# A change to a kernel

A Trainium2 kernel in raw Bass. Each change is traced through the code before it is run; then its result is given, and at the end why.

## The inputs

From the reference program:

~~~python
D_MODEL = 1024
BATCH = 1
SEQ = 1024
DEPTH = 1
DEC_BATCH = 8
DEC_SEQ = 8
PAST_LEN = 2048
PAGE_SIZE = 128
H_ATT = 8
DH_ATT = 64
H_IDX = 8
D_IDX = 64
TOPK_MAX = 256
Q_BLOCK = 128
LRU_W = 512
LRU_BLOCKS = 8
LRU_BS = LRU_W // LRU_BLOCKS
CONV_W = 4
LRU_C = 8.0
H_MEM = 4
DH_MEM = 128
N_MEM = 256
D_FF = 2816
N_BRANCH = 3
EPS = 1e-6
IN_SIZES = (H_ATT * DH_ATT, H_ATT * DH_ATT, H_ATT * DH_ATT, H_IDX * D_IDX, D_IDX, H_IDX,
            LRU_W, LRU_W, H_MEM * DH_MEM, N_BRANCH * D_MODEL)
D_IN = sum(IN_SIZES)
kernel_name = "hybrid_dsa_rglru_memxattn_macaron_step"
~~~

The reference program's inputs, by name, type and shape:

~~~text
x_prompt: float32 [1, 1024, 1024]
x_sample: float32 [8, 8, 1024]
cache_k: float32 [1, 160, 128, 8, 64]
cache_v: float32 [1, 160, 128, 8, 64]
cache_kidx: float32 [1, 160, 128, 64]
page_table: int32 [8, 16]
cache_mem_k: float32 [1, 8, 256, 4, 128]
cache_mem_v: float32 [1, 8, 256, 4, 128]
state_conv: float32 [1, 8, 3, 512]
state_h: float32 [1, 8, 512]
mem_prompt: float32 [1, 256, 1024]
norm_ffn1_g: float32 [1, 1024]
w_ffn1_in: float32 [1, 1024, 5632]
w_ffn1_out: float32 [1, 2816, 1024]
norm_mix_g: float32 [1, 1024]
w_in: float32 [1, 1024, 6728]
q_norm_g: float32 [1, 64]
k_norm_g: float32 [1, 64]
w_attn_o: float32 [1, 512, 1024]
conv_w: float32 [1, 4, 512]
conv_b: float32 [1, 512]
lru_wa: float32 [1, 8, 64, 64]
lru_ba: float32 [1, 512]
lru_wi: float32 [1, 8, 64, 64]
lru_bi: float32 [1, 512]
lru_lambda: float32 [1, 512]
w_lru_o: float32 [1, 512, 1024]
norm_mem_g: float32 [1, 1024]
w_mem_kv: float32 [1, 1024, 1024]
mem_q_norm_g: float32 [1, 128]
mem_k_norm_g: float32 [1, 128]
w_mem_o: float32 [1, 512, 1024]
w_out: float32 [1, 1024, 1024]
norm_ffn2_g: float32 [1, 1024]
w_ffn2_in: float32 [1, 1024, 5632]
w_ffn2_out: float32 [1, 2816, 1024]
~~~

## The kernel

This version passes the check below. Parts that the changes do not touch are left out, as marked.

~~~python
from contextlib import ExitStack, contextmanager
import numpy as np
import concourse.bass as bass
from concourse import mybir
F32 = mybir.dt.float32
F32R = mybir.dt.float32r
BF16 = mybir.dt.bfloat16
I32 = mybir.dt.int32
ALU = mybir.AluOpType
ACT = mybir.ActivationFunctionType
AX = mybir.AxisListType
P = 128
# ... lines 13 to 16 left out
NT = SEQ + NS
D = 1024
KT = D // P
# ... lines 20 to 29 left out
N_MEM = 256
# ... lines 31 to 36 left out
CH = [(0, 364), (364, 362), (726, 362)]
CW = 364
# ... lines 39 to 51 left out
    def at(self, name, shape, dt, offset):
        self.n += 1
        return self.nc.alloc_sbuf_tensor_at(f"{name}_{self.n}", shape, dt, offset=offset)
# ... lines 55 to 57 left out
    def sem(name):
        given.append(nc.alloc_semaphore(name=name))
        return given[-1]
# ... lines 61 to 63 left out
AT_H = 16512
AT_W = AT_H + 2 * KT * NT * 4
AT_C = AT_W + 9 * 4096
AT_X = AT_C + 4096
AT_A = AT_X + KT * NT * 4
# ... lines 69 to 72 left out
        for sem, value in job["needs"]:
# ... lines 74 to 76 left out
        at = 0
# ... lines 78 to 90 left out
        self.bank, self.x, self.chunks, self.gain, self.ones, self.hi, self.lo = bank, x, chunks, gain, ones, hi, lo
# ... lines 92 to 97 left out
        self.high, self.low, self.eps_set = sem(f"high{tag}"), sem(f"low{tag}"), sem(f"eps_set{tag}")
# ... lines 99 to 108 left out
        for c, (t0, w) in enumerate(self.chunks):
            act.activation(self.rs[:, t0:t0 + w], self.bank[c][:, 0:w], ACT.Sqrt, bias=self.eps[:, 0:1],
                           scale=1.0 / D).then_inc(self.rooted, 1)
        for n, t0, w, k in self.steps():
# ... lines 113 to 123 left out
        for n, t0, w, k in self.steps():
# ... lines 125 to 134 left out
        for n, t0, w, k in self.steps():
# ... lines 136 to 138 left out
def products(pe, out, w_hi, w_lo, a_hi, a_lo, ks, start, stop, flip=False):
    n = len(ks)
    for i, (kw, ka) in enumerate(ks):
        for j, (w, a) in enumerate(((w_hi, a_hi), (w_hi, a_lo), (w_lo, a_hi))):
            left, right = (a(ka), w(kw)) if flip else (w(kw), a(ka))
            mm = pe.matmul(out, left, right, start=(start and i == 0 and j == 0),
                           stop=(stop and i == n - 1 and j == 2))
    return mm
def ffn(nc, sem, mem, bank, norm, x, h_hi, h_lo, raw, w_hi, w_lo, w_in, w_out, tag):
# ... lines 148 to 152 left out
    loaded = [sem(f"unit_loaded{i}{tag}") for i in range(3)]
    high = sem(f"unit_high{tag}")
    low = sem(f"unit_low{tag}")
# ... lines 156 to 175 left out
    with nc.Block() as block:
        @block.sync
        def _(sp):
            with sp.Fori(0, G) as i:
                for u in range(6):
                    sp.wait_ge(low, i * 6 + u + 1)
                    dst = raw[:, u % 3, :]
                    dst = dst.rearrange("p (k n) -> p k n", k=KT) if u < 4 else \
                        dst.rearrange("p (a n) -> p a n", a=1)
                    sp.dma_start(dst, src(i, u)).then_inc(loaded[u % 3], 16)
        @block.gpsimd
        def _(pool):
            def low_part(i, u):
                pool.wait_ge(high, i * 6 + u + 1)
                pool.tensor_tensor(w_lo[:, u % 3, :], raw[:, u % 3, :], w_hi[:, u % 3, :].bitcast(F32),
                                   ALU.subtract).then_inc(low, 1)
            pool.sem_inc(low, RING)
            low_part(0, 0)
            low_part(0, 1)
            norm.on_pool(pool)
            with pool.Fori(0, G - 1) as i:
                for u in range(2, 6):
                    low_part(i, u)
                for u in range(2):
                    low_part(i + 1, u)
            for u in range(2, 6):
                low_part(G - 1, u)
# ... lines 203 to 235 left out
        def high_part(act, i, u, first=False):
            if u in (1, 2):
                act.wait_ge(out_ready, i * XC + XC)
            elif u in (3, 5):
                act.wait_ge(gate_ready, i * 6 + (3 if u == 3 else 6))
            elif u == 4:
                act.wait_ge(up_ready, i * 6 + 3)
            elif not first:
                act.wait_ge(up_ready, i * 6)
            act.wait_ge(loaded[u % 3], i * 32 + 16 * (u // 3 + 1))
            act.copy(w_hi[:, u % 3, :], raw[:, u % 3, :]).then_inc(high, 1)
# ... lines 247 to 262 left out
        def _(act):
            act.sem_inc(silu_done, RING)
            norm.squares(act)
            high_part(act, 0, 0, True)
            high_part(act, 0, 1)
            norm.roots(act)
            with act.Fori(0, G - 1) as i:
                act_round(act, i, False)
            act_round(act, G - 1, True)
# ... lines 272 to 303 left out
def decoder_step(nc, I, O):
    ctx = ExitStack()
    with ctx:
        mem = Memory(nc)
        bank_t = ctx.enter_context(nc.psum_tensor("bank", [P, 8, 512], F32))
        bank = [bank_t[:, b, :] for b in range(8)]
        h_hi = mem.at("h_hi", [P, KT, NT], F32R, AT_H)
        h_lo = mem.at("h_lo", [P, KT, NT], F32R, AT_H + KT * NT * 4)
        raw = mem.at("raw", [P, 3, 1024], F32, AT_W)
        w_hi = mem.at("w_hi", [P, 3, 1024], F32R, AT_W + 3 * 4096)
        w_lo = mem.at("w_lo", [P, 3, 1024], F32R, AT_W + 6 * 4096)
# ... lines 315 to 329 left out
        def dram(name, shape):
            return nc.dram_tensor(name, shape, F32, kind="Internal").ap()
        x_kept = dram("x_kept", (P, KT, NT))
        scratch = {name: dram(f"kept_{name}", (n, P, NT)) for name, n in
# ... lines 334 to 352 left out
        with phase(nc) as sem:
            mem_hi, mem_lo = memory_input(nc, sem, mem, bank, ident, ones, column, I)
            mk = MemoryKeys(sem, mem, bank, ident, ones, column, raw, w_hi, w_lo, mem_hi, mem_lo, mkT, mv, I, O)
            recurrence(nc, sem, mem, bank, ident, column, mk, I, O, scratch)
        with phase(nc) as sem:
            head_norms(nc, sem, mem, bank, ident, ones, ones_half, column, qT, kT, qmT, O, scratch)
        with phase(nc) as sem:
            attention(nc, sem, mem, bank, bank_t, ident, ident16, qT, kT, qmT, mkT, mv, bias, bias_s, rep, I, O)
        with phase(nc) as sem:
            merge(nc, sem, mem, bank, x, raw, w_hi, w_lo, qT, qmT, x_kept, I, scratch)
# ... lines 363 to 365 left out
def setup(nc, sem, mem, bank, x, ident, ones, ones_half, ident16, par, misc, I):
# ... lines 367 to 389 left out
    for t, (t0, w) in enumerate(TT):
        for half in range(2):
# ... lines 392 to 396 left out
    with nc.Block() as block:
        @block.sync
        def _(sp):
            for r, n, src in params:
                sp.dma_start(prow[r:r + n, :], src).then_inc(rows_loaded, 16)
            for name, key in (("gq", "q_norm_g"), ("gk", "k_norm_g")):
                for half in range(2):
                    sp.dma_start(prow[ROWS[name]:ROWS[name] + 1, half * DH:(half + 1) * DH],
                                 I[key]).then_inc(rows_loaded, 16)
        @block.gpsimd
        def _(pool):
            pool.memset(ident[:, :], 0.0).then_inc(cleared, 1)
            pool.memset(ident16[:, :], 0.0).then_inc(cleared, 1)
            pool.memset(ones[:, :], 1.0).then_inc(made, 1)
            pool.wait_ge(cleared, 2)
            for m in (ident, ident16):
                pool.affine_select(out=m[:, :], in_=m[:, :], compare_op=ALU.not_equal, fill=1.0, base=0,
                                   pattern=[[-1, P]], channel_multiplier=1).then_inc(made, 1)
            pool.memset(cb[:, :], 0.0).then_inc(cleared, 1)
            pool.memset(cb16[:, :], 0.0).then_inc(cleared, 1)
            pool.memset(b8[:, :], 1.0).then_inc(cleared, 1)
            pool.wait_ge(cleared, 5)
            for m, fill in ((cb, BARRED), (cb16, BIG)):
                pool.affine_select(out=m[:, :], in_=m[:, :], compare_op=ALU.is_ge, fill=fill, base=0,
                                   pattern=[[-1, P]], channel_multiplier=1)
            b8v = b8[:, :]
            pool.affine_select(out=b8v, in_=b8v, compare_op=ALU.is_ge, fill=0.0, base=0,
                               pattern=[[-8, DEC_B], [0, DEC_T]], channel_multiplier=1).then_inc(boxed, 1)
            pool.wait_ge(boxed, 1)
            pool.affine_select(out=b8v, in_=b8v, compare_op=ALU.is_ge, fill=0.0, base=7,
                               pattern=[[8, DEC_B], [0, DEC_T]], channel_multiplier=-1).then_inc(boxed, 1)
            pool.wait_ge(boxed, 2)
            pool.affine_select(out=u8[:, :], in_=b8v, compare_op=ALU.is_gt, fill=0.0, base=0,
                               pattern=[[1, NS]], channel_multiplier=-1).then_inc(boxed, 1)
        @block.tensor
        def _(pe):
            transposes_pe(pe, nc, jobs, ident, bank, None, evicted, turned)
        @block.scalar
        def _(act):
            for t, (t0, w) in enumerate(TT):
                act.dma_start(xin[0:w, t, :], x_rows[t] if t < 8 else s_rows).then_inc(x_loaded[t], 16)
            transposes_evict(act, act.copy, jobs, 0, bank, turned, evicted)
        @block.vector
        def _(dve):
            dve.memset(ones_half[:, :], 0.0).then_inc(zeroed, 1)
            dve.wait_ge(zeroed, 1)
            dve.memset(ones_half[0:DH, 0:DH], 1.0).then_inc(made, 1)
            dve.memset(ones_half[DH:P, DH:P], 1.0).then_inc(made, 1)
            dve.wait_ge(boxed, 3)
            dve.wait_ge(made, 5)
            dve.tensor_copy(misc["spread"][DH:DH + H, :].rearrange("p (h t) -> p h t", h=H),
                            ident[DH:DH + H, DH:DH + H].unsqueeze(2).to_broadcast([H, H, DEC_T]))
            dve.tensor_reduce(t8[:, :], ident[0:NS, 0:NS].rearrange("p (b t) -> p t b", b=DEC_B), AX.X, ALU.add)
            dve.tensor_reduce(cb8[:, :], u8[:, :].rearrange("p (b t) -> p t b", b=DEC_B), AX.X,
                              ALU.add).then_inc(zeroed, 1)
            dve.wait_ge(zeroed, 2)
            dve.tensor_scalar(cb8[:, :], cb8[:, :], BARRED, None, ALU.mult)
            transposes_evict(dve, dve.tensor_copy, jobs, 1, bank, turned, evicted)
# ... lines 455 to 466 left out
        def _(pe):
            transposes_pe(pe, nc, jobs, ident, bank, None, evicted, turned)
        @block.scalar
        def _(act):
            transposes_evict(act, act.copy, jobs, 0, bank, turned, evicted)
        @block.vector
        def _(dve):
            transposes_evict(dve, dve.tensor_copy, jobs, 1, bank, turned, evicted)
        @block.sync
        def _(sp):
            for t, (t0, w) in enumerate(TT):
                sp.wait_ge(evicted[0], t + 1)
                sp.wait_ge(evicted[1], t + 1)
                sp.dma_start(y_rows[t] if t < 8 else s_rows, rows[0:w, t, :]).then_inc(written, 16)
            sp.wait_ge(written, 16 * len(TT))
# ... lines 482 to 504 left out
def mixing_inputs(nc, sem, mem, bank, norm, x, x_kept, h_hi, h_lo, raw, w_hi, w_lo, ident, I, O, scratch, bias, bias_s, rep, misc):
# ... lines 506 to 511 left out
    N = len(units)
    first_free = [n for n, (kind, _, _) in enumerate(units) if kind not in ("kw", "qi")][0]
    staged = [n for n in range(N) if n >= first_free]
    at = AT_X
# ... lines 516 to 538 left out
    loaded = [sem(f"mix_loaded{i}") for i in range(3)]
    high, low = sem("mix_high"), sem("mix_low")
    ready = sem("mix_ready")
# ... lines 542 to 557 left out
        kind, j, _ = units[n]
# ... lines 559 to 573 left out
    with nc.Block() as block:
        @block.sync
        def _(sp):
            sp.dma_start(x_kept, x[:, :, :]).then_inc(kept, 16)
# ... lines 578 to 580 left out
            for n in range(N + 3):
                if n < N:
                    if n >= 3:
                        sp.wait_ge(low, n - 2)
                    sp.dma_start(raw[:, n % 3, :].rearrange("p (k c) -> p k c", k=KT),
                                 w_in[:, :, units[n][2]:units[n][2] + P]).then_inc(loaded[n % 3], 16)
# ... lines 587 to 611 left out
        def _(pool):
# ... lines 613 to 625 left out
            for n in range(N):
# ... lines 627 to 629 left out
                pool.wait_ge(high, n + 1)
                pool.tensor_tensor(w_lo[:, n % 3, :], raw[:, n % 3, :], w_hi[:, n % 3, :].bitcast(F32),
                                   ALU.subtract).then_inc(low, 1)
# ... lines 633 to 641 left out
        def _(pe):
# ... lines 643 to 711 left out
            for n, (kind, j, _) in enumerate(units):
                pe.wait_ge(low, n + 1)
                hi = lambda k, n=n: w_hi[:, n % 3, k * P:(k + 1) * P]
                lo = lambda k, n=n: w_lo[:, n % 3, k * P:(k + 1) * P]
                for c, (t0, w) in enumerate(CH):
                    q = 3 * n + c
                    if n == 0:
                        pe.wait_ge(norm.low, KT * (c + 1))
# ... lines 720 to 724 left out
                    mm.then_inc(ready, 1)
# ... lines 726 to 750 left out
        def _(act):
            def high_part(n):
                act.wait_ge(loaded[n % 3], 16 * (n // 3 + 1))
                if n >= 3:
                    act.wait_ge(ready, 3 * (n - 2))
                act.copy(w_hi[:, n % 3, :], raw[:, n % 3, :]).then_inc(high, 1)
# ... lines 757 to 768 left out
            act.wait_ge(norm.low, KT * len(CH))
            act.wait_ge(kept, 16)
            for n, (kind, j, _) in enumerate(units):
                if n + 2 < N:
                    high_part(n + 2)
                for c, (t0, w) in enumerate(CH):
                    q = 3 * n + c
                    act.wait_ge(ready, q + 1)
# ... lines 777 to 786 left out
                    if f == ACT.Copy:
                        act.copy(dst, src).then_inc(evicted, 1)
                    else:
                        act.activation(dst, src, f).then_inc(evicted, 1)
                    if n == 1 and c == 0:
                        for t, (a, rows) in enumerate(TT):
                            act.wait_ge(kw_turned, t + 1)
                            act.copy(kw_rows[0:rows, t, :], bank[3 + t % 4][0:rows, 0:DH + H]).then_inc(kw_copied, 1)
# ... lines 795 to 802 left out
                    if 0 <= s - 2 <= ix.sample_jobs and (s - 2) % DEC_B == DEC_B - 1 or s - 2 == ix.sample_jobs:
# ... lines 804 to 806 left out
                        act.copy(S_s[:, c4 * 512:c4 * 512 + w4], bank[5][0:NS, 0:w4]).then_inc(s_evicted, 1)
# ... lines 808 to 823 left out
        def _(dve):
# ... lines 825 to 829 left out
            dve.wait_ge(norm.low, KT * len(CH))
# ... lines 831 to 901 left out
def head_norms(nc, sem, mem, bank, ident, ones, ones_half, column, qT, kT, qmT, O, scratch):
    tiles = [("k", j) for j in range(4)] + [("q", j) for j in range(4)] + [("qm", j) for j in range(4)]
    N = len(tiles)
# ... lines 905 to 913 left out
    loaded = [sem(f"head_loaded{n}") for n in range(N)]
# ... lines 915 to 919 left out
    with nc.Block() as block:
        @block.sync
        def _(sp):
            for n, (kind, j) in enumerate(tiles):
                sp.dma_start(place[kind][:, j, :], scratch[kind][j]).then_inc(loaded[n], 16)
            kp = O["new_k_prompt"][0, 0].rearrange("(t p) h d -> p t (h d)", p=P)
            ks = O["new_k_sample"][0].rearrange("b t h d -> (b t) (h d)")
            for j in range(4):
                sp.wait_ge(evicted, 3 * (j + 1))
                sp.dma_start(kp[:, :, j * P:(j + 1) * P], rows[:, j % 2, 0:8, :]).then_inc(stored[j % 2], 16)
                sp.dma_start(ks[:, j * P:(j + 1) * P], rows[0:NS, j % 2, 8, :]).then_inc(stored[j % 2], 16)
            for s in range(2):
                sp.wait_ge(stored[s], 64)
        @block.scalar
        def _(act):
            for n, (kind, j) in enumerate(tiles):
                act.wait_ge(loaded[n], 16)
                if n >= 2:
                    act.wait_ge(summed, n - 1)
                act.activation(sq[:, n % 2, :], place[kind][:, j, :], ACT.Square).then_inc(squared, 1)
            act.wait_ge(summed, N)
            act.wait_ge(set_up, SETS)
            for c, (t0, w) in enumerate(CH):
                act.activation(rs[:, t0:t0 + w], bank[c][0:R, 0:w], ACT.Sqrt, bias=eps[:, 0:1]).then_inc(rooted, 1)
            for j in range(4):
                if j >= 2:
                    act.wait_ge(stored[j % 2], 32)
                for g, (a, b) in enumerate(V_TILES):
                    act.wait_ge(turned, 3 * j + g + 1)
                    r = P if g < 2 else NS
                    act.copy(rows[0:r, j % 2, a:b, :], bank[6 + (3 * j + g) % 2][0:r, 0:(b - a) * P].rearrange(
                        "p (t c) -> p t c", c=P)).then_inc(evicted, 1)
# ... lines 952 to 1010 left out
def recurrence(nc, sem, mem, bank, ident, column, mk, I, O, scratch):
    at = AT_A
# ... lines 1013 to 1027 left out
    at = AT_H + 8 * 4096
# ... lines 1029 to 1031 left out
    at = AT_X + 8192
# ... lines 1033 to 1038 left out
    x_in = [sem("lx_in0"), sem("lx_in1")]
# ... lines 1040 to 1045 left out
    conv_done, gates, gated, powers, rooted, y_done, y_out = (sem("conv_done"), sem("lru_gates"), sem("lru_gated"),
# ... lines 1047 to 1050 left out
    with nc.Block() as block:
        @block.sync
        def _(sp):
# ... lines 1054 to 1058 left out
            sp.dma_start(state[:, :], I["state_conv"][0].rearrange("b s c -> (b s) c")).then_inc(state_in, 16)
            for j in range(LT + 2):
                if j < LT:
                    if j >= 2:
                        sp.wait_ge(x_used, j - 1)
                    sp.dma_start(xp[:, j % 2, 3:XP], scratch["lx"][j][:, 0:SEQ]).then_inc(x_in[j % 2], 16)
                    sp.dma_start(xs[:, j % 2, :, 3:3 + DEC_T], scratch["lx"][j][:, SEQ:NT].rearrange(
                        "p (b t) -> p b t", b=DEC_B)).then_inc(x_in[j % 2], 16)
                if 1 <= j <= LT:
                    if j >= 3:
                        sp.wait_ge(y_done, j - 2)
                    sp.dma_start(gl[:, (j - 1) % 2, :], scratch["lg"][j - 1]).then_inc(gl_in[(j - 1) % 2], 16)
                if j >= 2:
                    sp.wait_ge(y_done, j - 1)
                    sp.dma_start(scratch["y"][j - 2], hh[:, :]).then_inc(y_out, 16)
# ... lines 1074 to 1082 left out
        def _(pool):
            for n in range(3):
                mk.load(pool, n)
            for n in range(mk.N):
                mk.split_low(pool, n)
                if n + 3 < mk.N:
                    mk.load(pool, n + 3)
        @block.tensor
        def _(pe):
# ... lines 1092 to 1096 left out
            for j in range(LT):
                pe.wait_ge(conv_done, j + 1)
                if j >= 1:
                    pe.wait_ge(gated, 6 * j)
                for g in range(2):
                    for c, (t0, w) in enumerate(CH):
                        pe.matmul(bank[3 * g + c][:, 0:w], wab[:, g, j, :], conv2[:, j % 2, t0:t0 + w], start=True,
                                  stop=True).then_inc(gates, 1)
# ... lines 1105 to 1110 left out
            pe.wait_ge(gated, 6 * LT)
            mk.turn(pe)
            pe.wait_ge(y_done, LT)
            pe.wait_ge(mk.copied, mk.N)
# ... lines 1115 to 1118 left out
        def _(act):
# ... lines 1120 to 1123 left out
            for j in range(LT + 1):
                if j < LT:
# ... lines 1126 to 1128 left out
                    for g, (dst, b) in enumerate(((r, "ba"), (ig, "bi"))):
                        for c, (t0, w) in enumerate(CH):
                            act.wait_ge(gates, 6 * j + 3 * g + c + 1)
                            act.activation(dst[:, t0:t0 + w], bank[3 * g + c][:, 0:w], ACT.Sigmoid,
                                           bias=column(b, j)).then_inc(gated, 1)
                    act.wait_ge(lam, 2)
                    act.wait_ge(gated, 6 * j + 6)
# ... lines 1136 to 1141 left out
                if j < LT:
                    for n in (2 * j, 2 * j + 1):
                        if n + 2 < mk.N:
                            mk.split_high(act, n + 2)
                        mk.copy(act, n)
# ... lines 1147 to 1152 left out
            act.copy(tails[:, :], bank[6][0:36, :]).then_inc(tail_copied, 1)
        @block.vector
        def _(dve):
# ... lines 1156 to 1166 left out
            def convolve(j):
# ... lines 1168 to 1170 left out
                dve.wait_ge(x_in[s], 32 * (j // 2 + 1))
# ... lines 1172 to 1190 left out
            def inputs(j):
                r, ig, a, th, conv = (t[:, j % 2, :] for t in (r2, ig2, a2, th2, conv2))
                dve.wait_ge(gated, 6 * j + 6)
# ... lines 1194 to 1248 left out
def memory_input(nc, sem, mem, bank, ident, ones, column, I):
    at = AT_H
    m_in = mem.at("m_in", [P, 2, D], F32, at)
    mT = mem.at("mT", [P, KT, N_MEM], F32, at + 8192)
    m_hi = mem.at("m_hi", [P, KT, N_MEM], F32R, at + 16384)
    m_lo = mem.at("m_lo", [P, KT, N_MEM], F32R, at + 24576)
    m_loaded, turned = sem("m_loaded"), sem("m_turned")
    evicted = [sem("m_evicted0"), sem("m_evicted1")]
    jobs = [dict(src=[m_in[:, t, (4 * half + q) * P:(4 * half + q + 1) * P] for q in range(4)],
                 dst=mT[:, 4 * half:4 * half + 4, t * P:(t + 1) * P],
                 psum=lambda b: b.rearrange("p (q n) -> p q n", q=4), needs=[(m_loaded, 16)])
            for t in range(2) for half in range(2)]
    with nc.Block() as block:
        @block.sync
        def _(sp):
            sp.dma_start(m_in[:, :, :], I["mem_prompt"][0].rearrange("(t p) d -> p t d", p=P)).then_inc(m_loaded, 16)
        @block.tensor
        def _(pe):
            transposes_pe(pe, nc, jobs, ident, bank, None, evicted, turned)
        @block.scalar
        def _(act):
            transposes_evict(act, act.copy, jobs, 0, bank, turned, evicted)
        @block.vector
        def _(dve):
            transposes_evict(dve, dve.tensor_copy, jobs, 1, bank, turned, evicted)
    norm = Norm(sem, mem, bank, mT, N_MEM, [(0, N_MEM)], column("g_mem", 0, KT), ones, m_hi, m_lo, "_mem", at + 32768)
    with nc.Block() as block:
        @block.tensor
        def _(pe):
            norm.on_pe(pe)
        @block.scalar
        def _(act):
            norm.squares(act)
            norm.roots(act)
        @block.vector
        def _(dve):
            norm.on_dve(dve)
        @block.gpsimd
        def _(pool):
            norm.on_pool(pool)
    return m_hi, m_lo
class MemoryKeys:
    def __init__(self, sem, mem, bank, ident, ones, column, raw, w_hi, w_lo, m_hi, m_lo, mkT, mv, I, O):
        self.bank, self.ident, self.ones, self.column = bank, ident, ones, column
        self.raw, self.w_hi, self.w_lo, self.m_hi, self.m_lo = raw, w_hi, w_lo, m_hi, m_lo
        self.mkT, self.mv, self.I, self.O = mkT, mv, I, O
        self.sq = mem.at("mk_sq", [P, 4, N_MEM], F32, AT_H)
        self.rs = mem.at("mk_rs", [P, 4, N_MEM], F32, AT_H + 4096)
        self.rows = mem.at("mk_rows", [P, 2, 512], F32, AT_H + 8192)
        self.eps = mem.at("mk_eps", [P, 1], F32, AT_H + 12288)
        self.loaded = [sem(f"mkv_loaded{i}") for i in range(3)]
        self.high, self.low, self.ready, self.copied = (sem("mkv_high"), sem("mkv_low"), sem("mkv_ready"),
# ... lines 1301 to 1305 left out
        self.N = 8
    def load(self, pool, n):
        w = self.I["w_mem_kv"][0].rearrange("(k p) n -> p k n", p=P)
        if n >= 3:
            pool.wait_ge(self.low, n - 2)
        pool.dma_start(self.raw[:, n % 3, :].rearrange("p (k c) -> p k c", k=KT),
                       w[:, :, n * P:(n + 1) * P]).then_inc(self.loaded[n % 3], 16)
    def split_low(self, pool, n):
        pool.wait_ge(self.high, n + 1)
        pool.tensor_tensor(self.w_lo[:, n % 3, :], self.raw[:, n % 3, :], self.w_hi[:, n % 3, :].bitcast(F32),
                           ALU.subtract).then_inc(self.low, 1)
    def split_high(self, act, n):
        act.wait_ge(self.loaded[n % 3], 16 * (n // 3 + 1))
        if n >= 3:
            act.wait_ge(self.ready, n - 2)
        act.copy(self.w_hi[:, n % 3, :], self.raw[:, n % 3, :]).then_inc(self.high, 1)
    def multiply(self, pe, n):
        pe.wait_ge(self.low, n + 1)
# ... lines 1324 to 1327 left out
        hi = lambda k: self.w_hi[:, n % 3, k * P:(k + 1) * P]
        lo = lambda k: self.w_lo[:, n % 3, k * P:(k + 1) * P]
        ks = [(k, k) for k in range(KT)]
        out = self.bank[6 + n % 2]
        if n < 4:
            mm = products(pe, out[:, 0:N_MEM], hi, lo, lambda k: self.m_hi[:, k, :], lambda k: self.m_lo[:, k, :],
                          ks, True, True)
        else:
            for t in range(2):
                mm = products(pe, out[:, t * P:(t + 1) * P], hi, lo, lambda k: self.m_hi[:, k, t * P:(t + 1) * P],
                              lambda k: self.m_lo[:, k, t * P:(t + 1) * P], ks, True, True, flip=True)
        mm.then_inc(self.ready, 1)
    def copy(self, act, n):
        act.wait_ge(self.ready, n + 1)
        if n < 4:
            act.copy(self.mkT[:, n, :], self.bank[6 + n % 2][:, 0:N_MEM]).then_inc(self.copied, 1)
        else:
            act.copy(self.mv[:, :, (n - 4) * P:(n - 3) * P],
                     self.bank[6 + n % 2][:, 0:2 * P].rearrange("p (t c) -> p t c", t=2)).then_inc(self.copied, 1)
# ... lines 1347 to 1376 left out
    def copy_rows(self, act):
        for t in range(2):
            act.wait_ge(self.k_turned, t + 1)
            act.copy(self.rows[:, t, :], self.bank[4 + t][:, :]).then_inc(self.k_copied, 1)
    def store(self, sp):
        sp.wait_ge(self.copied, self.N)
# ... lines 1383 to 1434 left out
def attention(nc, sem, mem, bank, bank_t, ident, ident16, qT, kT, qmT, mkT, mv, bias, bias_s, rep, I, O):
    jobs, plan = attention_plan()
    at = AT_X + 8192
# ... lines 1438 to 1444 left out
    kt4 = mem.at("kt4", [P, 2, 4, 512], F32, AT_H + 12 * NT * 4)
# ... lines 1446 to 1482 left out
    for entry, _ in plan:
# ... lines 1484 to 1494 left out
    def evict(eng, copy, me, entry, turn):
# ... lines 1496 to 1500 left out
        if kind == "turn":
# ... lines 1502 to 1504 left out
            copy(pt[:, g:g + w, :], b[:, 0:w * P].rearrange("p (g n) -> p g n", n=P)).then_inc(evicted[me], 1)
        elif kind == "oturn":
# ... lines 1507 to 1509 left out
            copy(dst[:, :, i * P:(i + 1) * P], b.rearrange("p (g n) -> p g n", g=4)).then_inc(evicted[me], 1)
        elif kind == "kt":
# ... lines 1512 to 1522 left out
            copy(dst, b.rearrange("p (g n) -> p g n", g=4)).then_inc(evicted[me], 1)
        elif kind == "pt":
# ... lines 1525 to 1527 left out
            if g < 2:
                copy(pts[:, 8 * g:8 * g + 8, :], b.rearrange("p (g n) -> p g n", n=NS)).then_inc(evicted[me], 1)
            else:
                copy(pts[0:DEC_T, PAGES, :], b[0:DEC_T, 0:NS]).then_inc(evicted[me], 1)
        elif kind == "mpt":
            if entry[1] >= 1:
                eng.wait_ge(used5, use_of[("mpv", entry[1] - 1)] + 1)
            copy(ptm[:, :, :], b[:, 0:64].rearrange("p (g n) -> p g n", g=2)).then_inc(evicted[me], 1)
        elif kind == "ot":
            b_ = entry[1]
            for e in range(2):
                r, at = slice(e * DH, (e + 1) * DH), SEQ + 8 * b_
                src = b[r, 0:96].rearrange("p (j c) -> p j c", c=32)[:, :, 8 * e:8 * e + DEC_T]
                copy(qT[r, 0:3, at:at + 8], src)
                ins = copy(qT[r, 3, at:at + 8], b[r, 112 + 8 * e:120 + 8 * e])
            ins.then_inc(evicted[me], 1)
        elif kind == "mot":
            b_ = entry[1]
            src = b[:, 0:160].rearrange("p (j c) -> p j c", c=40)[:, :, 0:DEC_T]
            copy(qmT[:, :, SEQ + 8 * b_:SEQ + 8 * b_ + 8], src).then_inc(evicted[me], 1)
    with nc.Block() as block:
        @block.sync
        def _(sp):
            sp.dma_start(table[:, :], I["page_table"].rearrange("b g -> (b g)").rearrange(
# ... lines 1552 to 1555 left out
            for b in range(DEC_B):
                pages = {}
                def page(u):
                    if u not in pages:
                        at = b * PAGES + u
                        pages[u] = sp.value_load(table[0:1, at:at + 1], min_val=0, max_val=I["cache_k"].shape[1] - 1)
                    return pages[u]
                def source(name, mem_name, u):
                    if u < PAGES:
                        return I[name][0][bass.ds(page(u), 1)].rearrange("a p h d -> p (a h d)")
                    return I[mem_name][0][b].rearrange("(t p) h d -> t p (h d)", p=P)[u - PAGES]
                for u in range(UP):
                    n = b * UP + u
                    if n >= KR:
                        before = divmod(n - KR, UP)
# ... lines 1571 to 1580 left out
        def _(pool):
            pool.memset(qbd[:, :, :, :], 0.0).then_inc(built0, 1)
            pool.memset(qmbd[:, :, :, :], 0.0).then_inc(built0, 1)
            pool.wait_ge(built0, 2)
            for j in range(4):
                for e in range(2):
                    h = 2 * j + e
                    r = slice(e * DH, (e + 1) * DH)
                    if h:
                        pool.wait_ge(built, h)
                    pool.tensor_copy(qbd[r, :, j, h * 8:h * 8 + 8],
                                     qT[r, j, SEQ:NT].rearrange("p (b t) -> p b t", b=DEC_B)).then_inc(built, 1)
            pool.wait_ge(built, H)
            for h in range(H_MEM):
                pool.tensor_copy(qmbd[:, :, h, h * 8:h * 8 + 8],
                                 qmT[:, h, SEQ:NT].rearrange("p (b t) -> p b t", b=DEC_B)).then_inc(built, 1)
# ... lines 1597 to 1734 left out
        def _(act):
            for entry, turn in plan:
                kind, s = entry[0], entry[1]
                evict(act, act.copy, 0, entry, turn)
# ... lines 1739 to 1750 left out
                elif kind == "sc":
# ... lines 1752 to 1756 left out
                    act.copy(ps[:, g * 512:g * 512 + w], bank[5][:, 0:w]).then_inc(freed5, 1)
# ... lines 1758 to 1769 left out
        def _(dve):
# ... lines 1771 to 1773 left out
            for entry, turn in plan:
# ... lines 1775 to 1810 left out
                elif kind == "pv":
                    dve.wait_ge(used5, use_of[entry] + 1)
                    if s >= 1:
                        dve.wait_ge(turned, turn_of[("ot", s - 1)] + 1)
                    dve.tensor_copy(os_[:, :], bank[5][:, 0:P]).then_inc(s_norm, 1)
                    dve.wait_ge(s_norm, s + 1)
                    dve.sem_inc(freed5, 1)
                elif kind == "mpv":
                    dve.wait_ge(m_exp, s + 1)
                    dve.reciprocal(st[0:32, 5:6], st[0:32, 4:5]).then_inc(m_inv, 1)
                    dve.wait_ge(m_inv, s + 1)
                    dve.wait_ge(used5, use_of[entry] + 1)
                    if s >= 1:
                        dve.wait_ge(turned, turn_of[("mot", s - 1)] + 1)
                    dve.tensor_scalar(om_[:, :], bank[5][0:32, :], st[0:32, 5:6], None, ALU.mult).then_inc(m_norm, 1)
                    dve.wait_ge(m_norm, s + 1)
# ... lines 1827 to 1841 stand in the diff
    high, low, ready = sem("mg_high"), sem("mg_low"), sem("mg_ready")
# ... lines 1843 to 1858 stand in the diff
                for half in range(2):
                    g = 2 * n + half
                    if g >= 2:
# ... lines 1862 to 1867 stand in the diff
                pool.wait_ge(high, n + 1)
                pool.tensor_tensor(w_lo[:, n % 3, :], raw[:, n % 3, :], w_hi[:, n % 3, :].bitcast(F32),
# ... lines 1870 to 1906 stand in the diff
                if u == 1 and br < 2:
# ... lines 1908 to 1924 stand in the diff
                for half in range(2):
                    g = 2 * n + half
                    dve.wait_ge(gate_in[g % 2], 16 * (g // 2 + 1))
                    for c, (t0, w) in enumerate(CH):
                        q = 3 * g + c
                        dve.wait_ge(ready, q + 1)
                        dst = m[:, 2 * u + half, t0:t0 + w]
                        out = dst if br == 0 else gated[:, q % 2, 0:w]
                        dve.tensor_tensor(out, bank[q % 6][:, 0:w], gate[:, g % 2, t0:t0 + w],
                                          ALU.mult).then_inc(taken, 1)
# ... lines 1935 to 2002 stand in the diff
        ("new_mem_k_prompt", (1, 1, N_MEM, H_MEM, P)), ("new_mem_v_prompt", (1, 1, N_MEM, H_MEM, P)),
        ("new_conv_prompt", (1, 1, 3, LRU_W)), ("new_h_prompt", (1, 1, LRU_W)),
        ("new_k_sample", (1, DEC_B, DEC_T, H, DH)), ("new_v_sample", (1, DEC_B, DEC_T, H, DH)),
        ("new_kidx_sample", (1, DEC_B, DEC_T, DH)), ("new_conv_sample", (1, DEC_B, 3, LRU_W)),
        ("new_h_sample", (1, DEC_B, LRU_W))]
def kernel(**inputs):
    import concourse.bacc as bacc
    from concourse.bass_utils import run_bass_kernel_spmd
    nc = bacc.Bacc("TRN2", target_bir_lowering=False, num_devices=1)
    arrays = {name: np.ascontiguousarray(a) for name, a in inputs.items()}
    I = {name: nc.dram_tensor(f"in_{name}", a.shape, mybir.dt.from_np(a.dtype), kind="ExternalInput").ap()
         for name, a in arrays.items()}
    O = {name: nc.dram_tensor(f"out_{name}", shape, F32, kind="ExternalOutput").ap() for name, shape in OUTS}
    decoder_step(nc, I, O)
    r = run_bass_kernel_spmd(nc, [{f"in_{name}": a for name, a in arrays.items()}], core_ids=[0])
    return tuple(r.results[0][f"out_{name}"] for name, _ in OUTS)
~~~

## The check

Each version is built for the chip and then run in the instruction-level simulator with its race detector on. The run must end, and the outputs must be finite and agree with the reference within bounds. A version can fail by a data race, a semaphore race, a deadlock, NaN or inf, wrong values, a read of memory that it has not written, or a refusal by the build. The simulator fills memory that was never written with NaN and refuses most reads of bytes that still belong to an earlier tile.

## Change 1, to the kernel above

~~~diff
--- before.py
+++ after.py
@@ -1827,15 +1827,15 @@
                     dve.sem_inc(freed5, 1)
 def merge(nc, sem, mem, bank, x, raw, w_hi, w_lo, qT, qmT, x_kept, I, scratch):
     T4 = 4 * NT * 4
-    o_hi = [mem.at(f"mo_hi{br}", [P, 4, NT], F32R, at) for br, at in enumerate((AT_A, AT_H + 3 * T4, AT_H + 2 * T4))]
-    o_lo = [mem.at(f"mo_lo{br}", [P, 4, NT], F32R, at) for br, at in enumerate((AT_A + T4, AT_H, AT_A + T4))]
-    oy = mem.at("oy", [P, 4, NT], F32, AT_H + 4 * NT * 4)
-    gate = mem.at("gate", [P, 2, NT], F32, AT_A + 8 * NT * 4)
-    gated = mem.at("gated", [P, 2, CW], F32, AT_A + 10 * NT * 4)
+    o_hi = [mem.at(f"mo_hi{br}", [P, 4, NT], F32R, at) for br, at in enumerate((AT_A, AT_H + 3 * T4, AT_H))]
+    o_lo = [mem.at(f"mo_lo{br}", [P, 4, NT], F32R, at) for br, at in enumerate((AT_A + T4, AT_A + 2 * T4, AT_H + T4))]
+    oy = mem.at("oy", [P, 4, NT], F32, AT_H + 2 * T4)
+    gate = mem.at("gate", [P, 2, NT], F32, AT_A + 3 * T4)
+    gated = mem.at("gated", [P, 2, CW], F32, AT_A + 3 * T4 + 2 * NT * 4)
     m = mem.at("m", [P, KT, NT], F32, AT_X)
-    m_hi = mem.at("m_hi2", [P, KT, NT], F32R, AT_H)
-    m_lo = mem.at("m_lo2", [P, KT, NT], F32R, AT_H + KT * NT * 4)
-    x2 = mem.at("x2", [P, KT, NT], F32, AT_A)
+    m_hi = mem.at("m_hi2", [P, KT, NT], F32R, AT_A)
+    m_lo = mem.at("m_lo2", [P, KT, NT], F32R, AT_H + 2 * T4)
+    x2 = mem.at("x2", [P, 4, NT], F32, AT_A + 2 * T4)
     branches = [("w_attn_o", qT), ("w_mem_o", qmT), ("w_lru_o", oy)]
     gate_of = [0, 2, 1]
     loaded = [sem(f"mg_loaded{i}") for i in range(3)]
@@ -1843,16 +1843,31 @@
     y_in, gate_in = sem("y_in"), [sem("gate_in0"), sem("gate_in1")]
     o_high, o_low = sem("o_high"), sem("o_low")
     taken, added = sem("mg_taken"), sem("mg_added")
-    N = 12
+    m_high, m_low, done = sem("m_high"), sem("m_low"), sem("wo_done")
+    x_in = [sem(f"x_in{i}") for i in range(4)]
+    w_out = I["w_out"][0].rearrange("(k p) n -> p k n", p=P)
+    N1, N2 = 12, KT
+    N = N1 + N2
+    ITEMS = 6 * N1
+    def ready_after(n):
+        return 6 * (n + 1) if n < N1 else ITEMS + 3 * (n + 1 - N1)
     with nc.Block() as block:
         @block.sync
         def _(sp):
             for n in range(N):
-                br, u = divmod(n, 4)
-                if n == 3:
-                    sp.dma_start(oy[:, :, :], scratch["y"].rearrange("j p n -> p j n")).then_inc(y_in, 16)
                 if n >= 3:
                     sp.wait_ge(low, n - 2)
+                if n >= N1:
+                    j = n - N1
+                    sp.dma_start(raw[:, n % 3, :].rearrange("p (k c) -> p k c", k=KT),
+                                 w_out[:, :, j * P:(j + 1) * P]).then_inc(loaded[n % 3], 16)
+                    if j == 0:
+                        sp.wait_ge(ready, ready_after(7))
+                    if j >= 4:
+                        sp.wait_ge(done, 3 * (j - 3))
+                    sp.dma_start(x2[:, j % 4, :], x_kept[:, j, :]).then_inc(x_in[j % 4], 16)
+                    continue
+                br, u = divmod(n, 4)
                 w = I[branches[br][0]][0].rearrange("(k p) n -> p k n", p=P)
                 sp.dma_start(raw[:, n % 3, :].rearrange("p (k c) -> p k c", k=4),
                              w[:, :, u * 256:(u + 1) * 256]).then_inc(loaded[n % 3], 16)
@@ -1862,6 +1877,9 @@
                         sp.wait_ge(taken, 3 * (g - 1))
                     sp.dma_start(gate[:, g % 2, :], scratch["g"][gate_of[br] * KT + 2 * u + half]
                                  ).then_inc(gate_in[g % 2], 16)
+                if n == 3:
+                    sp.wait_ge(o_low, 8)
+                    sp.dma_start(oy[:, :, :], scratch["y"].rearrange("j p n -> p j n")).then_inc(y_in, 16)
         @block.gpsimd
         def _(pool):
             for n in range(N):
@@ -1870,37 +1888,61 @@
                                    ALU.subtract).then_inc(low, 1)
         @block.tensor
         def _(pe):
-            for n in range(N):
+            for n in range(N1):
                 br, u = divmod(n, 4)
                 pe.wait_ge(low, n + 1)
-                pe.wait_ge(o_low, 4 * (br + 1))
                 for half in range(2):
                     for c, (t0, w) in enumerate(CH):
                         q = 3 * (2 * n + half) + c
                         if q >= 6:
                             pe.wait_ge(taken, q - 5)
-                        mm = products(pe, bank[q % 6][:, 0:w],
-                                      lambda k: w_hi[:, n % 3, k * 256 + half * P:k * 256 + half * P + P],
-                                      lambda k: w_lo[:, n % 3, k * 256 + half * P:k * 256 + half * P + P],
-                                      lambda k: o_hi[br][:, k, t0:t0 + w], lambda k: o_lo[br][:, k, t0:t0 + w],
-                                      [(k, k) for k in range(4)], True, True)
+                        for k in range(4):
+                            if u == 0 and half == 0 and c == 0:
+                                pe.wait_ge(o_low, 4 * br + k + 1)
+                            mm = products(pe, bank[q % 6][:, 0:w],
+                                          lambda k: w_hi[:, n % 3, k * 256 + half * P:k * 256 + half * P + P],
+                                          lambda k: w_lo[:, n % 3, k * 256 + half * P:k * 256 + half * P + P],
+                                          lambda k: o_hi[br][:, k, t0:t0 + w], lambda k: o_lo[br][:, k, t0:t0 + w],
+                                          [(k, k)], k == 0, k == 3)
                         mm.then_inc(ready, 1)
+            for j in range(N2):
+                n = N1 + j
+                pe.wait_ge(low, n + 1)
+                for c, (t0, w) in enumerate(CH):
+                    q = ITEMS + 3 * j + c
+                    if q - 6 < ITEMS:
+                        pe.wait_ge(taken, q - 5)
+                    else:
+                        pe.wait_ge(done, q - 5 - ITEMS)
+                    for k in range(KT):
+                        if j == 0:
+                            pe.wait_ge(m_low, 3 * k + c + 1)
+                        mm = products(pe, bank[q % 6][:, 0:w], lambda k: w_hi[:, n % 3, k * P:(k + 1) * P],
+                                      lambda k: w_lo[:, n % 3, k * P:(k + 1) * P], lambda k: m_hi[:, k, t0:t0 + w],
+                                      lambda k: m_lo[:, k, t0:t0 + w], [(k, k)], k == 0, k == KT - 1)
+                    mm.then_inc(ready, 1)
         @block.scalar
         def _(act):
             def high_part(n):
                 act.wait_ge(loaded[n % 3], 16 * (n // 3 + 1))
                 if n >= 3:
-                    act.wait_ge(ready, 6 * (n - 2))
+                    act.wait_ge(ready, ready_after(n - 3))
                 act.copy(w_hi[:, n % 3, :], raw[:, n % 3, :]).then_inc(high, 1)
             def split(br):
                 if br == 2:
                     act.wait_ge(y_in, 16)
-                if br:
-                    act.wait_ge(o_low, 4 * br)
                 for k in range(4):
                     act.copy(o_hi[br][:, k, :], branches[br][1][:, k, :]).then_inc(o_high, 1)
+            def merged_high(n):
+                for half in range(2):
+                    for c, (t0, w) in enumerate(CH):
+                        k = 2 * (n - 8) + half
+                        act.wait_ge(added, 24 + 3 * k + c + 1)
+                        if n == 8 and half == 0 and c == 0:
+                            act.wait_ge(ready, ready_after(7))
+                        act.copy(m_hi[:, k, t0:t0 + w], m[:, k, t0:t0 + w]).then_inc(m_high, 1)
+            high_part(0)
             split(0)
-            high_part(0)
             high_part(1)
             for n in range(N):
                 br, u = divmod(n, 4)
@@ -1908,17 +1950,29 @@
                     split(br + 1)
                 if n + 2 < N:
                     high_part(n + 2)
+                if 8 <= n < N1:
+                    merged_high(n)
         @block.vector
         def _(dve):
             def split(br):
+                if br == 1:
+                    dve.wait_ge(o_low, 4)
                 if br == 2:
-                    dve.wait_ge(ready, 24)
+                    dve.wait_ge(o_low, 8)
                 for k in range(4):
                     dve.wait_ge(o_high, 4 * br + k + 1)
                     dve.tensor_tensor(o_lo[br][:, k, :], branches[br][1][:, k, :], o_hi[br][:, k, :].bitcast(F32),
                                       ALU.subtract).then_inc(o_low, 1)
+            def merged_low(i):
+                k, c = divmod(i, 3)
+                t0, w = CH[c]
+                if i == 0:
+                    dve.wait_ge(ready, ready_after(7))
+                dve.wait_ge(m_high, i + 1)
+                dve.tensor_tensor(m_lo[:, k, t0:t0 + w], m[:, k, t0:t0 + w], m_hi[:, k, t0:t0 + w].bitcast(F32),
+                                  ALU.subtract).then_inc(m_low, 1)
             split(0)
-            for n in range(N):
+            for n in range(N1):
                 br, u = divmod(n, 4)
                 if u == 1 and br < 2:
                     split(br + 1)
@@ -1935,68 +1989,14 @@
                         if br:
                             dve.wait_ge(taken, q + 1)
                             dve.tensor_tensor(dst, dst, gated[:, q % 2, 0:w], ALU.add).then_inc(added, 1)
-    loaded = [sem(f"wo_loaded{i}") for i in range(3)]
-    high, low, ready, done = sem("wo_high"), sem("wo_low"), sem("wo_ready"), sem("wo_done")
-    m_high, m_low, x_in = sem("m_high"), sem("m_low"), sem("x_in")
-    w_out = I["w_out"][0].rearrange("(k p) n -> p k n", p=P)
-    N2 = KT
-    with nc.Block() as block:
-        @block.sync
-        def _(sp):
-            for n in range(N2):
-                if n == 3:
-                    sp.dma_start(x2[:, :, :], x_kept).then_inc(x_in, 16)
-                if n >= 3:
-                    sp.wait_ge(low, n - 2)
-                sp.dma_start(raw[:, n % 3, :].rearrange("p (k c) -> p k c", k=KT),
-                             w_out[:, :, n * P:(n + 1) * P]).then_inc(loaded[n % 3], 16)
-        @block.gpsimd
-        def _(pool):
-            for n in range(N2):
-                pool.wait_ge(high, n + 1)
-                pool.tensor_tensor(w_lo[:, n % 3, :], raw[:, n % 3, :], w_hi[:, n % 3, :].bitcast(F32),
-                                   ALU.subtract).then_inc(low, 1)
-        @block.tensor
-        def _(pe):
-            for n in range(N2):
-                pe.wait_ge(low, n + 1)
+                        if br == 2 and q > 48:
+                            merged_low(q - 49)
+            merged_low(23)
+            for j in range(N2):
+                dve.wait_ge(x_in[j % 4], 16 * (j // 4 + 1))
                 for c, (t0, w) in enumerate(CH):
-                    q = 3 * n + c
-                    if q >= 6:
-                        pe.wait_ge(done, q - 5)
-                    for k in range(KT):
-                        if n == 0 and c == 0:
-                            pe.wait_ge(m_low, k + 1)
-                        mm = products(pe, bank[q % 6][:, 0:w], lambda k: w_hi[:, n % 3, k * P:(k + 1) * P],
-                                      lambda k: w_lo[:, n % 3, k * P:(k + 1) * P], lambda k: m_hi[:, k, t0:t0 + w],
-                                      lambda k: m_lo[:, k, t0:t0 + w], [(k, k)], k == 0, k == KT - 1)
-                    mm.then_inc(ready, 1)
-        @block.scalar
-        def _(act):
-            def high_part(n):
-                act.wait_ge(loaded[n % 3], 16 * (n // 3 + 1))
-                if n >= 3:
-                    act.wait_ge(ready, 3 * (n - 2))
-                act.copy(w_hi[:, n % 3, :], raw[:, n % 3, :]).then_inc(high, 1)
-            for k in range(KT):
-                act.copy(m_hi[:, k, :], m[:, k, :]).then_inc(m_high, 1)
-                if k < 2:
-                    high_part(k)
-            for n in range(2, N2):
-                high_part(n)
-        @block.vector
-        def _(dve):
-            for k in range(KT):
-                dve.wait_ge(m_high, k + 1)
-                dve.tensor_tensor(m_lo[:, k, :], m[:, k, :], m_hi[:, k, :].bitcast(F32),
-                                  ALU.subtract).then_inc(m_low, 1)
-            dve.wait_ge(m_low, KT)
-            dve.wait_ge(x_in, 16)
-            for n in range(N2):
-                for c, (t0, w) in enumerate(CH):
-                    q = 3 * n + c
-                    dve.wait_ge(ready, q + 1)
-                    dve.tensor_tensor(x[:, n, t0:t0 + w], bank[q % 6][:, 0:w], x2[:, n, t0:t0 + w],
+                    dve.wait_ge(ready, ITEMS + 3 * j + c + 1)
+                    dve.tensor_tensor(x[:, j, t0:t0 + w], bank[(ITEMS + 3 * j + c) % 6][:, 0:w], x2[:, j % 4, t0:t0 + w],
                                       ALU.add).then_inc(done, 1)
 OUTS = [("y_prompt", (1, SEQ, D)), ("y_sample", (DEC_B, DEC_T, D)), ("new_k_prompt", (1, 1, SEQ, H, DH)),
         ("new_v_prompt", (1, 1, SEQ, H, DH)), ("new_kidx_prompt", (1, 1, SEQ, DH)),
~~~

### Trace

1. The diff, in order:
   - Addresses: `o_hi`, `o_lo`, `oy`, `gate`, `gated`, `m_hi` move, and `x2` moves and shrinks to four slots.
   - Semaphores: `m_high`, `m_low`, `done` and `x_in[4]` join the first block. `N` becomes 20, and `ready_after` is new.
   - SP: units 12 to 19 load `w_out` and `x_kept`. The `oy` load moves after unit 3's gates, behind `o_low` 8.
   - PE: `o_low` is waited on per k, and the w_out products follow in the same queue, on banks `q % 6`.
   - ACT: `high_part` uses `ready_after`, `split` loses its `o_low` wait, and `merged_high(n)` comes after `high_part(n + 2)` for n = 8..11.
   - DVE: `split` waits change, `merged_low(q - 49)` runs inside the item loop, and the final add reads `x2[:, j % 4]`.
   - The second block goes, and with it the barrier between blocks.

2. Space. NT = 1088, so T4 = 17408. AT_W = 16512 + 69632 = 86144; AT_C = 123008; AT_X = 127104; AT_A = 161920. `gate` starts at 161920 + 52224 = 214144 and ends at 222848. `gated` adds 2·364·4 = 2912 and ends at 225760. The Trainium skill's SBUF page gives 224 KiB active per partition, 229376 bytes, less a 16 KiB scratch. AT_H = 16512 lies just above 16384, which fits a scratch at the bottom. So 3616 bytes remain above `gated`. What else might live up there is in left-out lines.

3. Is any branch operand overwritten while still needed? The addresses of qT and qmT are not printed; the old layout suggests AT_H and AT_H + 2·T4.
   - `o_hi[2]` on AT_H: ACT writes it after `y_in` 16. SP issues that load only after `o_low` 8, by which point both earlier splits have read their sources.
   - `oy` on AT_H + 2·T4: also behind `o_low` 8.
   - `o_lo[1]` on AT_A + 2·T4 overlaps no other operand then live in this block.
   The removed ACT wait is therefore covered for br = 2 through SP. For br = 1, `o_hi[1]` stays at AT_H + 3·T4, where no split source was seen.

4. Do `m_hi` and `m_lo` land on live data? `m_hi` covers `o_hi[0]` and `o_lo[0]`; its first write waits for `ready_after(7)` = 48, when PE has finished branches 0 and 1. `m_lo` covers `oy` and `o_hi[1]`. `oy` was last read by split(2), whose `o_low` 12 precedes PE's 49th item, which precedes `added` 26 and so `m_high` 1. These overlaps are ordered. `x2` covers `o_lo[1]`, and SP waits for 48 before the first fill.

5. Weights and PE.
   - Slot reuse: `high_part(12)` waits `ready_after(9)` = 60; `high_part(15)` waits `ready_after(12)` = 75. Both match PE's counts of six per unit, then three.
   - First accumulation: k = 0 has start and k = 3 stop, each a list of one pair, so a group starts once.
   - Banks: q = 72..77 wait `taken` 67..72; q = 78 waits `done` 1. Each bank is evacuated first.
   - x2 refill: j = 4 waits `done` 3; j = 7 waits `done` 12.

6. Early trips. SP loads units 0 and 1; gate g = 2 waits `taken` 3, g = 3 waits 6. DVE does split(0), q = 0..5, then split(1) at n = 1. ACT does high_part(0), split(0), high_part(1), high_part(2), split(1). `o_low` 8 is reached at n = 1 on DVE, so SP's wait after unit 3's gates passes. Progress continues normally through branch 1.

7. Now branch 2, where DVE depends on ACT inside the item loop. Question: can `m_high` 1 arrive while DVE stands at q = 49? The lines: `if br == 2 and q > 48: merged_low(q - 49)` and within it `dve.wait_ge(m_high, i + 1)`. At q = 49 DVE has done its product, so `taken` = 50, and its add, so `added` = 24 + 2 = 26. It then waits for `m_high` ≥ 1 before touching q = 50.

8. Who gives `m_high` 1? ACT in loop trip n = 8, through `merged_high(8)`. Its conditions, `added` 25 and `ready` 48, hold. But the trip first runs `high_part(n + 2)`, that is `high_part(10)`: `act.wait_ge(loaded[1], 16 * (10 // 3 + 1))` = 64. Slot 1 is filled by units 1, 4, 7 and 10, so 64 requires unit 10's DMA.

9. Can SP have issued unit 10's load? In program order it follows unit 9's gates. For n = 9, half 0, g = 18 and SP waits `taken` 3·17 = 51; half 1, g = 19, waits 54. Only after both does n = 10 begin with `low` 8 and the load. `taken` is 50, and only DVE's product at q = 50 makes it 51.

10. The ring: DVE, before q = 50, waits for `m_high` 1. ACT, before `merged_high(8)`, waits for unit 10's load. SP, before that load, waits for `taken` 51. `taken` 51 needs DVE at q = 50. Could ACT reach `merged_high(8)` earlier? No: `high_part(10)` precedes it on the same queue. Could SP run ahead? No: `taken` counts only q's product, once per q, and cannot exceed 50. The ring closes whatever the timing.

11. Remaining places: `merged_low(23)` gives the last tile after the loop's 0..22 (q = 49..71), and the final adds wait x_in and ready with matching counts. None of this is reached.

12. Forecast: up to q = 49 the printed orderings hold, and no certain earlier fault was found. The wait cycle among DVE, ACT and SP in branch 2 is met on every schedule, so the run should stop there without completing.

Verdict before the run: it deadlocks (chance of passing: 3 in 100).

### Result

The version deadlocked.

~~~text
DeadlockException: Deadlock detected!
simulate(): machine quiescent with 54 timeline(s) still parked — deadlock:
  core 0 I-21032: parked on SemWait { wait: SyncWait { sync_type: semaphore, id: 111, ant_name: Some("mg_taken"), wait_mode: sem_ge_imm, wait_value: Some(51), wait_reg: None }, receive_overhead_ns: 0 }
  core 0 I-21099: parked on SemWait { wait: SyncWait { sync_type: semaphore, id: 103, ant_name: Some("mg_high"), wait_mode: sem_ge_imm, wait_value: Some(11), wait_reg: None }, receive_overhead_ns: 35 }
  core 0 I-21865: parked on SemWait { wait: SyncWait { sync_type: semaphore, id: 111, ant_name: Some("mg_taken"), wait_mode: sem_ge_imm, wait_value: Some(51), wait_reg: None }, receive_overhead_ns: 29 }
[cut]
~~~

## Trying a fix

Steps 7 to 10 already found this fault. `mg_taken` 51 is what SP awaits before gate 18, and PE before q = 56; `mg_high` 11 is Pool behind `high_part(10)`. ACT must run `merged_high(n)` first, since it needs only unit n. The message is cut after these waits.

~~~diff
--- before.py
+++ after.py
@@ -1949,8 +1949,8 @@
                 if u == 1 and br < 2:
                     split(br + 1)
+                if 8 <= n < N1:
+                    merged_high(n)
                 if n + 2 < N:
                     high_part(n + 2)
-                if 8 <= n < N1:
-                    merged_high(n)
         @block.vector
         def _(dve):
~~~

`merged_high(8)` needs `added` 25 to 30, from q = 48 to 53; DVE's waits there are met in step. `taken` then reaches 54, SP loads unit 10, and `high_part(10)` follows. Units 9 to 11 repeat this: unit n + 2's load needs at most `taken` 6(n + 1). After it, `m_high` 24 frees the w_out products. The printed overlaps are ordered; what lies under the moved `gated` rests on left-out lines. Chance of passing: 88 in 100.

The patched version passed the check.

The run confirms that the swap in ACT's loop ends the ring and leaves the outputs within bounds; nothing was run on a chip. It cures the fault. It gives up one overlap: for n = 8 to 11, `high_part(n + 2)` no longer goes ahead of `merged_high(n)`. No other printed place needs the same mending. The forecast was loose on one count: `m_high` 24 is needed only for `m_low` 24, the last wait in unit 12's third chunk, and the w_out products before it wait for less.

## Why change 1 failed

The rule comes from the code: a queue blocked on a wait issues nothing behind it, so no wait may stand ahead of work that its own fulfilment needs. Before the change the splits of `m` ran in a later block, after every `taken` increment, so the order of weight loads and gates could not hold them up. On a chip the waits would likewise never be met (not run).

The trace in hindsight. Steps 7 to 10 decided it; 51, 64 and 54 recount as stated. Step 4 is false where it says "`added` 26 and so `m_high` 1": q = 48 makes `added` 25, the value `merged_high(8)` waits for. The ordering it claims still holds.

Step 2 left open what else occupies the top of SBUF, and step 3 inferred the places of qT and qmT from the old layout; the left-out lines decide both. The patched version keeps these addresses, so the check raised no objection to them. No second fault showed.

To carry over. When a block merge puts a wait inside an evacuation loop, follow the producer's queue through every earlier wait, weight loads and gate slots included, and compare each with the count the loop has reached at that trip.
